# A change to a kernel

A Trainium2 kernel in raw Bass. Each change is traced through the code before it is run; then its result is given, and at the end why.

## The inputs

From the reference program:

~~~python
D_MODEL = 1024
BATCH = 1
SEQ = 256
DEPTH = 2
HEAD_DIM = 64
D_MIX = D_MODEL
NSA_HEADS = (D_MIX // 2) // HEAD_DIM
NSA_KV_HEADS = 2
NSA_GROUP = NSA_HEADS // NSA_KV_HEADS
CMP_LEN = 32
CMP_STRIDE = 16
CMP_HIDDEN = 256
SLC_BLOCK = 64
SLC_TOPK = 16
WINDOW = 512
WIN_BLOCK = 128
SEL_QBLOCK = 64
N_BRANCH = 3
CONV_CH = D_MIX // 4
CONV_K = 31
RET_HEADS = (D_MIX // 4) // HEAD_DIM
RET_CHUNK = 128
ROPE_BASE = 10000.0
D_FF = ((8 * D_MODEL // 3 + 255) // 256) * 256
N_EXPERTS = 8
TOP_K = 2
MOE_BLOCK = 256
NSA_Q_W = NSA_HEADS * HEAD_DIM
NSA_KV_W = NSA_KV_HEADS * HEAD_DIM
NSA_GATE_W = NSA_HEADS * N_BRANCH
RET_W = RET_HEADS * HEAD_DIM
IN_SPLITS = (NSA_Q_W, NSA_KV_W, NSA_KV_W, NSA_KV_W, NSA_KV_W, NSA_KV_W, NSA_KV_W, NSA_GATE_W, 2 * CONV_CH, RET_W, RET_W, RET_W, RET_W)
D_IN = NSA_Q_W + 6 * NSA_KV_W + NSA_GATE_W + 2 * CONV_CH + 4 * RET_W
NEG_INF = -1e30
FORCE_SCORE = 1e9
EPS = 1e-6
kernel_name = 'hybrid_nsa_conformer_retention_moe'
def setup_inputs(seed: int = 0) -> dict:
    key = jax.random.key(seed)
    ks = jax.random.split(key, 20)
    L = DEPTH
    ND = (DEPTH + 1) // 2
    NM = DEPTH // 2
    nrm = lambda k, shape, s: jax.random.normal(k, shape, jnp.float32) * s
    return {
        'x': nrm(ks[0], (BATCH, SEQ, D_MODEL), 1.0),
        'ln_attn': 1.0 + nrm(ks[1], (L, D_MODEL), 0.1),
        'w_in': nrm(ks[2], (L, D_MODEL, D_IN), D_MODEL ** -0.5),
        'cmp_pe': nrm(ks[3], (L, 2, CMP_LEN, HEAD_DIM), 0.1),
        'cmp_w1': nrm(ks[4], (L, 2, CMP_LEN * HEAD_DIM, CMP_HIDDEN), (CMP_LEN * HEAD_DIM) ** -0.5),
        'cmp_w2': nrm(ks[5], (L, 2, CMP_HIDDEN, HEAD_DIM), CMP_HIDDEN ** -0.5),
        'conv_w': nrm(ks[6], (L, CONV_K, CONV_CH), CONV_K ** -0.5),
        'conv_b': nrm(ks[7], (L, CONV_CH), 0.02),
        'conv_ln_g': 1.0 + nrm(ks[8], (L, CONV_CH), 0.1),
        'conv_ln_b': nrm(ks[9], (L, CONV_CH), 0.02),
        'conv_pw': nrm(ks[10], (L, CONV_CH, CONV_CH), CONV_CH ** -0.5),
        'ret_gn': 1.0 + nrm(ks[11], (L, RET_W), 0.1),
        'w_out': nrm(ks[12], (L, D_MIX, D_MODEL), D_MIX ** -0.5),
        'ln_ffn': 1.0 + nrm(ks[13], (L, D_MODEL), 0.1),
        'ffn_w13': nrm(ks[14], (ND, D_MODEL, 2 * D_FF), D_MODEL ** -0.5),
        'ffn_w2': nrm(ks[15], (ND, D_FF, D_MODEL), D_FF ** -0.5),
        'router': nrm(ks[16], (NM, D_MODEL, N_EXPERTS), D_MODEL ** -0.5),
        'moe_w13': nrm(ks[17], (NM, N_EXPERTS, D_MODEL, 2 * D_FF), D_MODEL ** -0.5),
        'moe_w2': nrm(ks[18], (NM, N_EXPERTS, D_FF, D_MODEL), D_FF ** -0.5),
        'ln_final': 1.0 + nrm(ks[19], (D_MODEL,), 0.1),
    }
def setup_inputs(seed=0):
    import zlib
    import numpy as np
    out = dict(_drawn_inputs(seed))
    spreads = {}
    factors = {'conv_ln_b': 3.084}
    for name, (base, spread) in spreads.items():
        noise = np.random.default_rng([zlib.crc32(name.encode()), seed]).standard_normal(out[name].shape)
        drawn = base * np.exp(spread * noise) if base else spread * noise
        out[name] = __import__('jax').numpy.asarray(drawn.astype(out[name].dtype))
    for name, factor in factors.items():
        out[name] = (out[name] * factor).astype(out[name].dtype)
    return out
~~~

## The kernel

This version passes the check below. Parts that the changes do not touch are left out, as marked.

~~~python
from contextlib import ExitStack
import numpy as np
import concourse.bass as bass
from concourse import mybir
F32 = mybir.dt.float32
F32R = mybir.dt.float32r
BF16 = mybir.dt.bfloat16
I32 = mybir.dt.int32
ALU = mybir.AluOpType
ACT = mybir.ActivationFunctionType
AX = mybir.AxisListType
P = 128
D = 1024
T = 256
NT = T // P
KD = D // P
DEPTH = 2
HD = 64
# ... lines 19 to 22 left out
CB = 16
CONV_CH, CONV_K = 256, 31
NC = CONV_CH // P
RET_HEADS = 4
D_FF = 2816
FC = 256
STEPS = D_FF // FC
# ... lines 30 to 35 left out
SLOTS = 3
SLOT = 6144
FFN_ITEM = KD * 2 * FC + (FC // P) * D
MIX_ITEMS = (KD * 768, KD * 768, KD * 536, KD * 768, 16 * CMP_HID + 2 * P, 16 * CMP_HID + 2 * HD + 2 * CONV_CH,
             KD * 512, KD * 512)
MIX_OFF = [sum(MIX_ITEMS[:n]) * P for n in range(len(MIX_ITEMS) + 1)]
# ... lines 42 to 44 left out
for _name, _n in (("ident", P), ("causal", P), ("cmp_add", NT * CB), ("cmp_keep", NT * CB), ("head_block", HEADS),
                  ("cos", NT * HD), ("sin", NT * HD), ("decay", RET_HEADS * T), ("before", P), ("ones", P),
                  ("slot", NT * P), ("earlier", EXPERTS * EXPERTS)):
# ... lines 48 to 52 left out
for _name, _n in (("ln_attn", KD), ("ln_ffn", KD), ("pe", 2 * 16), ("conv_w", NC * CONV_K), ("conv_b", NC),
                  ("conv_g", NC), ("conv_beta", NC), ("ret_gn", RET_HEADS * HD)):
    PARAMS[_name] = (PARAM_COLS, _n)
    PARAM_COLS += _n
UNITS = [(br, g, i, c, n) for br in range(2) for g in range(2) for i, c, n in ((0, 0, 4), (1, 0, 2), (1, 2, 2))]
CONV_PARTS = 16
# ... lines 59 to 75 stand in the diff
          11: [("out", 3), ("asum", 0), ("asum", 1), ("osum", 0), ("attn_sum", 0)]}
TAIL = [("osum", 1), ("pre", 0), ("out_rest", 0), ("attn_sum", 1), ("pre", 1), ("out_rest", 1), ("out_rest", 2), ("xT", 0),
        ("xT", 1), ("out_rest", 3), ("xT", 2), ("xT", 3)]
MIXER = [OPEN[l] + HEAD + [z for k in range(len(UNITS))
                           for z in [("probT", k)] + AHEAD.get(k, []) + [("score", k + 2)] * (k + 2 < len(UNITS)) +
                           BESIDE[k] + [("pv", k)]] + TAIL for l in range(DEPTH)]
EARLIER = (("stat", 0), ("nT", 0), ("stat", 1))
STATED = {("kcv", 1): 0}
PSUM_GROUPS = {"nT": 2, "q": 1, "ks": 1, "score": 1, "kcv": 1, "cg": 1, "ca": 1, "probT": 1, "vsw": 1, "pv": 1,
               "rqk": 1, "rvg": 1, "hid": 1, "hidT": 1, "cmpkv": 1, "retT": 1, "cscore": 2, "rets": 2,
               "cprobT": 1, "reto": 1, "cpv": 1, "convT": 1, "convB": 1, "attn_sum": 1, "conv_pw": 1, "retcat": 1, "out": 1,
               "xT": 1}
OUT_BANK = (4, 5, 6, 7)
# ... lines 89 to 100 left out
PIECE = 1024
UP = KD * 2 * FC // PIECE
# ... lines 103 to 120 left out
LOADS = ((2, 0, MIX_ITEMS[2]), (3, 0, MIX_ITEMS[3]), (1, 0, MIX_ITEMS[1]), (0, 0, MIX_ITEMS[0]), (4, 0, MIX_ITEMS[4]),
         (5, 0, W1V), (6, 0, MIX_ITEMS[6]), (7, 0, MIX_ITEMS[7]))
VW, RET, CONV, QK, W1K, W1VN, WO = range(7)
# ... lines 124 to 133 stand in the diff
    return 16 * (n // SLOTS + 1)
class Pass:
    def __init__(self, tiles, steps, q0, u0, n0):
        self.tiles, self.steps, self.q0, self.u0, self.n0 = tiles, steps, q0, u0, n0
    def up(self, J, p):
        return self.q0 + J * PIECES + p - DOWN * (J > 0)
    def down(self, J, c):
        return self.up(J + 1, UP if J < self.steps - 1 else 0) + c
    def end(self):
        return self.q0 + self.steps * PIECES
    def up_pair(self, J, h):
        return self.up(J, 2 * h) // 2
    def down_pair(self, J):
        return self.down(J, 0) // 2
    def unit(self, J, i=0):
# ... lines 149 to 151 left out
    def slot(self, J):
        return (self.n0 + J) % SLOTS
# ... lines 154 to 181 left out
def hybrid_trunk_kernel(nc, x_in, consts_in, params_in, mix_in, ffn_in, moe_in, router_in, final_in, out):
    with ExitStack() as ctx:
        def sb(name, shape, dt=F32):
            return ctx.enter_context(nc.sbuf_tensor(name, shape, dt))
        def sem(name):
            return ctx.enter_context(nc.semaphore(name))
        ps = ctx.enter_context(nc.psum_tensor("ps", [P, BANKS, 512], F32))
        cst = sb("cst", [P, CONST_COLS])
        ring_at = nc.sbuf_base
        ring = sb("ring", [P, SLOTS, SLOT])
        ringl = nc.alloc_sbuf_tensor_at("ringl", [P, SLOTS, SLOT], F32R, offset=ring_at)
# ... lines 193 to 200 left out
        stat = sb("stat", [P, 4, NT])
# ... lines 202 to 204 left out
        def arena_of(start, end):
            at = [start]
# ... lines 207 to 217 left out
        kT = early("kT", [P, 2, 2, T])
# ... lines 219 to 221 left out
        rqk = early("rqk", [P, NT, 2 * RET_HEADS, HD])
# ... lines 223 to 230 left out
        ro = mix("ro", [P, NT, RET_HEADS, HD])
# ... lines 232 to 237 left out
        hid = mix("hid", [P, 2, 2, 2 * CB])
# ... lines 239 to 279 left out
        whU, wlU = place("whU", [P, UP, PIECE]), place("wlU", [P, UP, PIECE])
        hTr = nc.alloc_sbuf_tensor_at("hTr", [P, KD, T], F32, offset=arena_at + 4 * place_at[0])
        hTh, hTl = place("hTh", [P, KD, T]), place("hTl", [P, KD, T])
# ... lines 283 to 286 left out
        gTlY = place("gTlY", [P, 1, FC // P, P])
        place_at[0] = EARLY_WORDS + 2 * NT * FC + 544
        pick = place("pick", [P, NT, 2 * P])
        gThX = nc.alloc_sbuf_tensor_at("gThX", [P, NT, FC // P, P], F32R, offset=arena_at + 4 * place_at[0])
        yeh = place("yeh", [P, 2, 512])
        gTlX = nc.alloc_sbuf_tensor_at("gTlX", [P, NT, FC // P, P], F32R, offset=arena_at + 4 * place_at[0])
        yel = place("yel", [P, 2, 512])
        ystage = [nc.alloc_sbuf_tensor_at(f"ystage{b}", [P, 2, 512], F32, offset=arena_at + 4 * (place_at[0] - 1024 * (2 - b)))
                  for b in range(2)]
        whD, wlD = place("whD", [P, DOWN, PIECE]), place("wlD", [P, DOWN, PIECE])
        gTh, gTl = place("gTh", [P, NT, FC // P, P]), place("gTl", [P, NT, FC // P, P])
        pickT = gTh[:, 1, :, :]
# ... lines 299 to 305 stand in the diff
        warm = sb("warm", [P, T], BF16)
        res = xn
        xrow = nc.alloc_sbuf_tensor_at("xrow", [P, NT, D], F32, offset=hT_at)
        xe = [nc.alloc_sbuf_tensor_at(f"xe{b}", [P, D], F32, offset=xn_at + 4 * D * b) for b in range(2)]
        ycomb = [nc.alloc_sbuf_tensor_at(f"ycomb{q}", [P, D], F32, offset=(hT_at, xn_at)[q // 2] + 4 * D * (q % 2))
# ... lines 311 to 320 left out
        slot_full = [sem(f"slot_full{s}") for s in range(SLOTS)]
        down_full = [sem(f"down_full{s}") for s in range(SLOTS)]
        s_x = [sem(f"s_x{i}") for i in range(NT)]
        s_ident = sem("s_ident")
        s_par = sem("s_par")
        s_half = sem("s_half")
# ... lines 327 to 355 left out
        s_hi = sem("s_hi")
        s_lo = sem("s_lo")
# ... lines 358 to 374 left out
        s_warm = sem("s_warm")
        s_mhT = sem("s_mhT")
        s_mhTl = sem("s_mhTl")
# ... lines 378 to 383 stand in the diff
        s_list = sem("s_list")
        s_idx = sem("s_idx")
        s_xrow = sem("s_xrow")
# ... lines 387 to 410 left out
        def bank(l, stage, k=0, j=0):
            return ps[:, GROUP[(l, stage, k, j)][0], :]
        def full(eng, l, stage, k=0, j=0):
            b, n = GROUP[(l, stage, k, j)]
            eng.wait_ge(bank_full[b], n)
        def freed(eng, l, stage, k=0, j=0):
            b, n = GROUP[(l, stage, k, j)]
            eng.wait_ge(bank_free[b], n)
        def is_full(ins, l, stage, k=0, j=0):
            ins.then_inc(bank_full[GROUP[(l, stage, k, j)][0]], 1)
        def is_free(ins, l, stage, k=0, j=0):
            ins.then_inc(bank_free[GROUP[(l, stage, k, j)][0]], 1)
# ... lines 423 to 429 stand in the diff
            return slice(None), i, slice(h * 512, (h + 1) * 512)
        def wh_down(f, J, c):
            return whU[:, c, :] if J == f.steps - 1 else whD[:, c, :]
        def wl_down(f, J):
            return wlU[:, 0:DOWN, :] if J == f.steps - 1 else wlD[:]
# ... lines 435 to 446 left out
        def _(sp):
            def retired(n, up_only):
                if n < 0:
                    return
                f, at = occupant(n)
                if f is None and at[1] == VW:
                    sp.wait_ge(s_rk, at[0] + 1)
                elif f is None:
                    full(sp, at[0], *LAST_READ[at[1]])
                elif up_only:
                    sp.wait_ge(s_lo, f.up_pair(at, 1) + 1)
                else:
                    sp.wait_ge(s_lo, f.down_pair(at) + 1)
            def mix_words(l, m, a, b):
# ... lines 461 to 466 stand in the diff
                words = LOADS[m][2] - LOADS[m][1]
# ... lines 468 to 473 stand in the diff
                    src = mix_in[l, MIX_OFF[5]:MIX_OFF[6]].rearrange("(p n) -> p n", p=P)
                    sp.dma_start(item(l, m)[:, words:words + PW], src[:, W1V:W1V + PW]).then_inc(s_pw, 16)
            def up_words(f, J, src):
                n = f.load(J)
                retired(n - SLOTS, True)
                w = slice(0, UP * PIECE)
                sp.dma_start(ring[:, f.slot(J), w], src[J][:, w]).then_inc(slot_full[f.slot(J)], 16)
            def down_words(f, J, src):
                n = f.load(J)
                retired(n - SLOTS, False)
                w = slice(UP * PIECE, FFN_ITEM)
                sp.dma_start(ring[:, f.slot(J), w], src[J][:, w]).then_inc(down_full[f.slot(J)], 16)
            def ffn_items(f, src):
                for J in range(f.steps):
                    up_words(f, J, src)
                    if J > 0:
                        down_words(f, J - 1, src)
# ... lines 491 to 500 stand in the diff
                    if l == 0 and m == 3:
                        sp.dma_start(router[:], router_in).then_inc(s_late, 16)
                        sp.dma_start(gfin[:], final_in).then_inc(s_late, 16)
# ... lines 504 to 507 left out
            sp.wait_ge(s_over, 1)
            more = sp.value_load(over[0:1, 0:1], min_val=0, max_val=1)
            with sp.If(more > 0):
                ffn_items(MOE[1], moe_in)
            for i in range(NT):
                for h in range(2):
                    sp.wait_ge(s_res, 2 * i + h + 1)
                    sp.dma_start(out[i * P:(i + 1) * P, h * 512:(h + 1) * 512], res[half_of(i, h)]).then_inc(s_out, 16)
            sp.wait_ge(s_out, 2 * NT * 16)
        @block.tensor
        def _(pe):
# ... lines 519 to 527 left out
            def landed(l, m):
                n = mix_load(l, m)
                pe.wait_ge(slot_full[n % SLOTS], filled(n))
            def weights(l, m, width):
                return item(l, m)[:, 0:KD * width].rearrange("p (k n) -> p k n", k=KD)
            def split_ready(l, n):
                pe.wait_ge(s_mlo, len(SPLITS) * l + n + 1)
            def width_major(o, l, n, half):
# ... lines 536 to 548 stand in the diff
                for k in range(KD):
                    if m == VW and l == 0 and k == KD // 2:
                        landed(l, m)
                    last = mm(o, hT[:, k, i * P:(i + 1) * P], w[:, k, col:col + n], k == 0, k == KD - 1)
                return last
            def keep_busy(o, n):
                for _ in range(n):
                    mm(o[:, 0:T], warm[:, 0:P], warm[:], True, True)
# ... lines 557 to 581 left out
            def mixer(l):
                for stage, k in MIXER[l]:
# ... lines 584 to 610 left out
                    elif stage == "vsw":
# ... lines 612 to 614 left out
                        if l == 0:
                            pe.wait_ge(s_half, 16)
                        else:
                            landed(l, VW)
                        is_full(token_major(o[:, 0:280], l, VW, 536, k, 0, 280), l, stage, k)
                    elif stage == "rqk":
# ... lines 621 to 624 left out
                        if k:
                            last.then_inc(s_rk, 1)
                    elif stage == "rqk_end":
# ... lines 628 to 634 stand in the diff
                        for half in range(2):
                            freed(pe, l, "nT", k, half)
                        is_full(token_major(begin(l, stage, k), l, RET, 768, k, 256, 512), l, stage, k)
                    elif stage == "score":
# ... lines 639 to 641 left out
                        if k == 0:
                            freed(pe, l, "ks")
# ... lines 644 to 821 left out
            def three(o, ah, al, bh, bl, first, final):
                mm(o, ah, bh, first, False)
                mm(o, ah, bl, False, False)
                return mm(o, al, bh, False, final)
            def up(f, J, p, half=0, only=None):
                pe.wait_ge(s_lo, f.up_pair(J, p // 2) + 1)
                for i in range(f.tiles) if only is None else (only,):
                    if f is DENSE and J == 0:
                        pe.wait_ge(s_hTl, 2 * i + p // 2 + 1)
                    t = slice((half + i) * P, (half + i + 1) * P)
                    for h in range(2):
                        k = 2 * p + h
                        w = slice(h * 512, (h + 1) * 512)
                        last = three(ps[:, up_bank(f, J, i), :], hTh[:, k, t], hTl[:, k, t], whU[:, p, w], wlU[:, p, w],
                                     k == 0, k == KD - 1)
                if only != 0:
                    last.then_inc(s_piece, 1)
# ... lines 839 to 844 left out
            def down_part(f, J, i, c, n):
                pe.wait_ge(s_lo, f.down_pair(J) + 1)
# ... lines 847 to 1005 left out
        def _(act):
            A = nc.scalar.activation
            def square(n, i, h):
                A(xn[half_of(i, h)], x[half_of(i, h)], ACT.Square, accum_out=stat[:, h, i:i + 1]).then_inc(s_ss, 1)
            def root(n, i):
# ... lines 1011 to 1013 left out
                A(stat[:, 0, i:i + 1], stat[:, 1, i:i + 1], ACT.Ln, bias=stat[:, 2, i:i + 1], scale=1.0 / D)\
                    .then_inc(s_log, 1)
                act.wait_ge(s_log, logs + 1)
                A(stat[:, 3, i:i + 1], stat[:, 0, i:i + 1], ACT.Exp, scale=-0.5).then_inc(s_root, 1)
            def inverse_root(o, var, logs):
                A(var, var, ACT.Ln).then_inc(s_log, 1)
                act.wait_ge(s_log, logs + 1)
                return A(o, var, ACT.Exp, scale=-0.5)
            def mixer(l):
                for stage, k in MIXER[l]:
                    if l and (stage, k) in EARLIER:
                        continue
                    if stage == "stat":
                        act.wait_ge(s_x[k], 16)
# ... lines 1028 to 1030 left out
                    elif stage == "split":
                        t = slice(k * P, (k + 1) * P)
                        for half in range(2):
                            freed(act, l, "nT", k, half)
                            c = slice(4 * half, 4 * half + 4)
# ... lines 1036 to 1057 stand in the diff
                        for i in range(NT):
                            freed(act, l, "vsw", i)
                        A(gates[:], gates[:], ACT.Sigmoid).then_inc(s_gates, 1)
                        act.preload_act_table_set(LOG_EXP)
                    elif stage == "vsw":
                        full(act, l, stage, k)
                        o = bank(l, stage, k)
                        A(vv[:, k, :, :, :].rearrange("p b g d -> p (b g d)"), o[:, 0:256], ACT.Copy)
                        is_free(A(gates[:, k, :, :].rearrange("p h b -> p (h b)"), o[:, 256:280], ACT.Copy),
                                l, stage, k)
                    elif stage == "rvg":
                        full(act, l, stage, k)
# ... lines 1070 to 1158 left out
                    elif stage == "xT" and l:
                        i, h = divmod(k, 2)
                        if h:
                            act.wait_ge(s_root, NT * 3 + i + 1)
                            A(xh[:, i, :], x[:, i, :], ACT.Copy, scale=stat[:, 3, i:i + 1]).then_inc(s_xh, 1)
                    elif stage == "xT" and l == 0:
# ... lines 1165 to 1167 left out
                        A(hTh[z], hT[z], ACT.Copy).then_inc(s_hTh, 1)
            def hi_up(f, J, p):
                if p == 0:
                    act.wait_ge(slot_full[f.slot(J)], filled(f.load(J)))
                if J:
                    act.wait_ge(s_piece, f.up(J - 1, p) + 1)
                elif f.q0:
                    act.wait_ge(s_piece, f.q0)
                A(whU[:, p, :], ring[:, f.slot(J), p * PIECE:(p + 1) * PIECE], ACT.Copy).then_inc(s_hi, 1)
            def hi_down(f, J, c):
                if c == 0:
                    act.wait_ge(down_full[f.slot(J)], down_filled(f.load(J)))
                if J == f.steps - 1:
                    act.wait_ge(s_piece, f.up(J, c) + 1)
# ... lines 1182 to 1185 left out
                A(wh_down(f, J, c), ring[:, f.slot(J), (UP + c) * PIECE:(UP + c + 1) * PIECE], ACT.Copy)\
                    .then_inc(s_hi, 1)
            def hidden(f, J):
                act.wait_ge(s_piece, f.up(J, UP - 1) + 1)
                for i in range(f.tiles):
                    A(silu[:, i, :], ps[:, up_bank(f, J, i), 0:FC], ACT.Silu,
                      scale=stat[:, 3, i:i + 1] if f is DENSE else 1.0).then_inc(s_silu, 1)
# ... lines 1193 to 1197 left out
            def dense():
# ... lines 1199 to 1207 left out
                for J in range(STEPS):
# ... lines 1209 to 1219 left out
                    else:
                        hi_down(DENSE, J, 0)
                        hi_down(DENSE, J, 1)
                        hidden(DENSE, J)
                act.preload_act_table_set(LOG_EXP)
                turned(DENSE, STEPS - 1)
                for i in range(NT):
                    for h in range(2):
                        act.wait_ge(s_dense, 2 * i + h + 1)
                        square(2, i, h)
                    root(2, i)
            def picked(ex):
                t = slice(ex * P, (ex + 1) * P)
                for c in range(KD):
# ... lines 1234 to 1236 left out
                    last = A(hTh[:, c, t], ps[:, GATHER[c // 2], a:a + P], ACT.Copy,
# ... lines 1238 to 1250 left out
            def rows_out(i):
                act.wait_ge(s_gather, UP)
                A(xrow[:, i, :], x[:, i, :], ACT.Copy, scale=stat[:, 3, i:i + 1]).then_inc(s_xrow, 1)
                act.wait_ge(s_xrow, i + 1)
                act.dma_start(xrows[i * P:(i + 1) * P, :], xrow[:, i, :]).then_inc(s_xst, 16)
            def summed(f, rnd, e):
# ... lines 1257 to 1260 left out
                for n in range(2):
                    A(ystage[k % 2][:, n, :], ps[:, 4 + n, :], ACT.Copy).then_inc(s_yev, 1)
# ... lines 1263 to 1265 left out
            def experts(rnd):
# ... lines 1267 to 1273 left out
                for J in range(ROUND):
# ... lines 1275 to 1296 left out
                    if J == TURN_AT:
                        act.wait_ge(s_spt, rnd + 1)
                        A(pickT, ps[:, LIST, 0:T].rearrange("p (i t) -> p i t", i=NT), ACT.Copy).then_inc(s_sptc, 1)
# ... lines 1300 to 1305 left out
            def final(rnd):
# ... lines 1307 to 1310 left out
                A(yeh[:, 0, :], ps[:, 4, :], ACT.Copy).then_inc(s_yeh, 1)
                act.wait_ge(s_piece, f.end())
                A(yeh[:, 1, :], ps[:, 5, :], ACT.Copy).then_inc(s_yeh, 1)
# ... lines 1314 to 1338 left out
        def _(dve):
# ... lines 1340 to 1351 left out
            def normed(n, i):
                rooted(n, i)
                V.tensor_scalar(xn[:, i, :], x[:, i, :], stat[:, 3, i:i + 1], None, ALU.mult).then_inc(s_xn, 1)
# ... lines 1355 to 1363 left out
            def conv_part(l, part):
# ... lines 1365 to 1367 left out
                for k in taps:
                    for c in range(NC):
# ... lines 1370 to 1375 left out
                        else:
                            ins = V.scalar_tensor_tensor(out=o, in0=win, scalar=w[:, c, k:k + 1],
                                                         in1=cacc[:, (CONV_K - k) % 2, c, :], op0=ALU.mult,
                                                         op1=ALU.add)
                        if k == CONV_K - 1:
                            if c == NC - 1:
                                ins.then_inc(s_conv, 1)
                        else:
                            ins.then_inc(v_done, 1)
                            made[0] += 1
            def mixer(l):
                for stage, k in MIXER[l]:
                    if l and (stage, k) in EARLIER:
                        continue
                    if stage == "stat":
                        mean_square(0, k)
                        normed(0, k)
                    elif stage == "nT":
# ... lines 1394 to 1400 left out
                    elif stage == "split":
                        dve.wait_ge(s_mhT, NT * l + k + 1)
                        t = slice(k * P, (k + 1) * P)
                        for half in range(2):
                            c = slice(4 * half, 4 * half + 4)
                            last = V.tensor_tensor(hTl[:, c, t], hT[:, c, t], hTh[:, c, t].bitcast(F32), ALU.subtract)
# ... lines 1407 to 1421 stand in the diff
                        full(dve, l, stage)
                        src = bank(l, stage).rearrange("p (v c j r) -> p v j c r", v=2, c=CB, j=8, r=2)
                        pe_ = param(l, "pe").rearrange("p (v h j) -> p v h j", v=2, h=2)
                        for g in range(2):
                            for r in range(2):
                                for hi in range(2):
                                    lo = r * HD
                                    for v in range(2):
                                        last = V.tensor_tensor(
                                            blocks[lo:lo + HD, v, hi, :, g, 0:NBLK],
                                            src[g * HD:(g + 1) * HD, v, :, hi:hi + NBLK, r],
# ... lines 1433 to 1485 left out
                    elif stage == "cscore":
# ... lines 1487 to 1500 left out
                        V.tensor_tensor(cs2[:].rearrange("p i h c -> p (i h) c"), c3, spread(st[:, 0, :], 2, CB),
                                        ALU.subtract).then_inc(s_cs2, 1)
# ... lines 1503 to 1513 left out
                    elif stage == "rets":
                        n = T - k * P
                        for b in range(2):
                            full(dve, l, stage, k, b)
                            dec = const("decay").rearrange("p (u b t) -> p u b t", u=2, b=2)[:, :, b, 0:n]
# ... lines 1519 to 1530 stand in the diff
                        link(V.tensor_reduce(st[:, 0, :], r3, AX.X, ALU.add))
                        link(V.tensor_scalar(st[:, 1, :], st[:, 0, :], 1.0 / HD, None, ALU.mult))
                        link(V.tensor_tensor(r3, r3, spread(st[:, 1, :], 2, HD), ALU.subtract))
# ... lines 1534 to 1537 left out
                    elif stage == "retnorm":
                        r3 = ro[:].rearrange("p i h d -> p (i h) d")
                        q3 = rsq.rearrange("p i h d -> p (i h) d")
                        st = rst[:].rearrange("p s i h -> p s (i h)")
                        gn = param(l, "ret_gn").rearrange("p (h d) -> p h d", h=RET_HEADS)
# ... lines 1543 to 1553 left out
                        is_free(V.tensor_tensor(cln[:], o, spread(clst[:, 1, :], 2, CONV_CH), ALU.subtract), l, "convT")
# ... lines 1555 to 1582 left out
                    elif stage == "xT":
# ... lines 1584 to 1586 left out
                        z = (slice(None), slice(4 * h, 4 * h + 4), slice(i * P, (i + 1) * P))
                        is_free(V.tensor_tensor((hTr if l else hT)[z], bank(l, stage, k).rearrange("p (c t) -> p c t", c=4),
                                                spread(gain[:, 4 * h:4 * h + 4], 2, P), ALU.mult), l, stage, k)
                        if l == 0:
                            dve.wait_ge(s_hTh, k + 1)
                            V.tensor_tensor(hTl[z], hT[z], hTh[z].bitcast(F32), ALU.subtract).then_inc(s_hTl, 1)
# ... lines 1593 to 1595 left out
                                token_low(0)
            def token_low(i):
                dve.wait_ge(s_xh, i + 1)
# ... lines 1599 to 1604 stand in the diff
                V.tensor_tensor(wlU[:, w, :], raw, whU[:, w, :].bitcast(F32), ALU.subtract).then_inc(s_lo, 1)
            def lo_down(f, J):
                dve.wait_ge(s_hi, f.down(J, DOWN - 1) + 1)
                raw = ring[:, f.slot(J), UP * PIECE:FFN_ITEM].rearrange("p (r n) -> p r n", r=DOWN)
                high = whU[:, 0:DOWN, :] if J == f.steps - 1 else whD[:]
                V.tensor_tensor(wl_down(f, J), raw, high.bitcast(F32), ALU.subtract).then_inc(s_lo, 1)
            def hidden(f, J):
                for i in range(f.tiles):
                    dve.wait_ge(s_silu, f.unit(J, i) + 1)
                    o = ps[:, up_bank(f, J, i), FC:2 * FC]
                    if f is DENSE:
                        ins = V.scalar_tensor_tensor(out=gated[:, i, :], in0=o, scalar=stat[:, 3, i:i + 1],
                                                     in1=silu[:, i, :], op0=ALU.mult, op1=ALU.mult)
                    else:
                        ins = V.tensor_tensor(gated[:, i, :], o, silu[:, i, :], ALU.mult)
                    ins.then_inc(s_gated, 1)
            def turned(f, J):
                for i in range(f.tiles):
                    dve.wait_ge(s_gTh, f.unit(J, i) + 1)
                    V.tensor_tensor(g_low(f, J, i), ps[:, up_bank(f, J, i), 0:FC].rearrange("p (c t) -> p c t", c=DOWN),
                                    g_high(f, J, i).bitcast(F32), ALU.subtract).then_inc(s_gTl, 1)
            def dense():
# ... lines 1627 to 1629 left out
                for J in range(STEPS):
# ... lines 1631 to 1633 left out
                        lo_up(DENSE, J + 1, 0)
                    hidden(DENSE, J)
                    if J < STEPS - 1:
                        lo_up(DENSE, J + 1, 1)
                    lo_down(DENSE, J)
                turned(DENSE, STEPS - 1)
                def summed(i, n):
                    dve.wait_ge(s_ysum, 2 * i + n + 1)
                    V.tensor_tensor(x[half_of(i, n)], ps[:, 4 + 2 * i + n, :], x[half_of(i, n)], ALU.add)\
                        .then_inc(s_dense, 1)
                summed(0, 0)
                summed(0, 1)
# ... lines 1646 to 1652 left out
            def routing():
# ... lines 1654 to 1672 left out
                for i in range(NT):
                    V.tensor_scalar(rwork[:, 0, i, :], logit[:, i, :], rmax[:, 0, i:i + 1], stat[:, 3, i:i + 1],
                                    ALU.subtract, ALU.mult).then_inc(s_m1, 1)
# ... lines 1676 to 1819 left out
            V.tensor_copy(beforeb[:], const("before"))
            V.tensor_copy(onesb[:], const("ones"))
            link(V.tensor_reduce(cmx[:], const("before"), AX.X, ALU.add))
# ... lines 1823 to 1844 left out
        def _(pool):
# ... lines 1846 to 1852 left out
            for l in range(DEPTH):
                if l:
                    pool.wait_ge(s_ysum, 2 * NT)
                for g in range(2):
                    G.memset(kT[(1 - g) * HD:(2 - g) * HD, g, :, :], 0.0).then_inc(s_kzero, 1)
# ... lines 1858 to 1911 left out
def _layout(a):
    f = {n: np.asarray(v) for n, v in a.items()}
    q = [np.r_[c * HD:(c + 1) * HD, (4 + c) * HD:(5 + c) * HD] for c in range(HPG)]
    at = lambda s, n: np.arange(s, s + n)
    kc, vc, ks, vs, kw, vw = (at(512 + n * 128, 128) for n in range(6))
    gl, conv = at(1280, 24), at(1304, 512)
# ... lines 1918 to 1938 left out
    def ffn(w13, w2):
        n = w13.shape[0]
        up = w13.reshape(n, KD, P, 2, STEPS, FC).transpose(0, 4, 2, 1, 3, 5).reshape(n, STEPS, P, -1)
# ... lines 1942 to 1960 left out
~~~

## The check

Each version is built for the chip and then run in the instruction-level simulator with its race detector on. The run must end, and the outputs must be finite and agree with the reference within bounds. A version can fail by a data race, a semaphore race, a deadlock, NaN or inf, wrong values, a read of memory that it has not written, or a refusal by the build. The simulator fills memory that was never written with NaN and refuses most reads of bytes that still belong to an earlier tile.

## Change 1, to the kernel above

~~~diff
--- before.py
+++ after.py
@@ -59,17 +59,16 @@
 def conv(a, b):
     return [("conv", n) for n in range(a, b)]
 OPEN = ([("stat", 0), ("nT", 0), ("busy", 0), ("stat", 1), ("split", 0), ("nT", 1), ("split", 1), ("piece", 0), ("vsw", 0),
-         ("vsw", 1), ("rqk", 0), ("rqk", 1), ("rvg", 0), ("piece", 1), ("piece", 2), ("piece", 3), ("rvg", 1), ("cg", 0),
-         ("piece", 4), ("ca", 0), ("piece", 5)] + conv(0, 1) + [("piece", 6)] + conv(1, 2),
+         ("piece", 1), ("vsw", 1), ("piece", 2), ("rqk", 0), ("rqk", 1), ("cg", 0), ("piece", 3), ("ca", 0)] + conv(0, 3) +
+        [("piece", 4), ("rvg", 0)] + conv(3, 4) + [("piece", 5), ("rvg", 1)] + conv(4, 5) + [("piece", 6)] + conv(5, 6),
         [("stat", 0), ("nT", 0), ("stat", 1), ("split", 0), ("piece", 0), ("vsw", 0), ("nT", 1), ("split", 1), ("piece", 1),
-         ("piece", 2), ("piece", 3), ("rvg", 0), ("vsw", 1), ("rqk", 0), ("rqk", 1), ("piece", 4), ("cg", 0), ("piece", 5),
-         ("ca", 0)] + conv(0, 1) + [("piece", 6)] + conv(1, 2) + [("rvg", 1)])
-HEAD = [("rqk_end", 0)] + conv(2, 3) + [("rqk_end", 1)] + conv(3, 4) + [("piece", 7), ("q", 0), ("retT", 0)] + conv(4, 6) + \
-       [("q", 1), ("retT", 1)] + conv(6, 8) + [("ks", 0)] + conv(8, 10) + [("kcv", 0), ("score", 0), ("score", 1), ("kcv", 1)]
+         ("piece", 2), ("piece", 3), ("rvg", 0), ("cg", 0), ("piece", 4), ("ca", 0)] + conv(0, 1) + [("piece", 5), ("vsw", 1)] +
+        conv(1, 4) + [("rqk", 0), ("rqk", 1), ("piece", 6)] + conv(4, 6) + [("rvg", 1)])
+HEAD = [("rqk_end", 0)] + conv(6, 7) + [("rqk_end", 1)] + conv(7, 8) + [("piece", 7), ("q", 0), ("retT", 0)] + conv(8, 10) + \
+       [("q", 1), ("retT", 1)] + conv(10, 12) + [("ks", 0)] + conv(12, 13) + [("kcv", 0), ("score", 0), ("score", 1), ("kcv", 1)]
 AHEAD = {6: [("convB", 0), ("hidT", 0), ("hidT", 1), ("rsilu", 0), ("rroot", 0)], 8: [("retcat", 0)]}
-BESIDE = {0: [("rets", 0)] + conv(10, 12), 1: [("rets", 1)] + conv(12, 14), 2: [("hid", 0)] + conv(14, 16),
-          3: [("reto", 0), ("convT", 0)], 4: [("cnorm", 0), ("croot", 0), ("hid", 1)],
-          5: [("cnorm", 1), ("retnorm", 0)],
+BESIDE = {0: [("rets", 0)] + conv(13, 15), 1: [("rets", 1)] + conv(15, 16), 2: [("reto", 0), ("convT", 0)],
+          3: [("hid", 0), ("cnorm", 0)], 4: [("croot", 0), ("hid", 1), ("retnorm", 0)], 5: [("cnorm", 1)],
           6: [("retnorm", 1)], 7: [("cmpkv", 0), ("conv_pw", 0)],
           8: [("cscore", 0), ("out", 0)], 9: [("out", 1)],
           10: [("cprobT", 0), ("out", 2), ("cpv", 0), ("cpv", 1)],
@@ -124,10 +123,11 @@
 LAST_READ = (None, ("rqk", 1, 0), ("kcv", 0, 0), ("ks", 0, 0), ("cmpkv", 0, 0), ("cmpkv", 0, 0),
              ("out", 2, 0), ("out", 3, 0))
 LAYER_LOADS = len(LOADS) + STEPS
-SPLITS = ((VW, 536, 280, "rqk", 1), (CONV, 768, 512, "cg", 0), (CONV, 768, 256, "ca", 0), (RET, 768, 0, "rqk", 1),
-          (QK, 768, 0, "q", 0), (QK, 768, 256, "q", 1), (QK, 768, 512, "ks", 0), (CONV, 768, 0, "kcv", 0))
+SPLITS = ((VW, 536, 280), (CONV, 768, 512), (CONV, 768, 256), (RET, 768, 0), (QK, 768, 0), (QK, 768, 256), (QK, 768, 512),
+          (CONV, 768, 0))
 RQK_K, CG, CA, RQK_Q, Q0, Q1, KS, KCV = range(8)
-HOMES = 4
+HOME = (0, 1, 2, 3, 1, 2, 0, 3)
+HELD = {4: ("cg", 0), 5: ("ca", 0), 7: ("rqk", 1)}
 def mix_load(l, m):
     return l * LAYER_LOADS + m
 def filled(n):
@@ -299,7 +299,7 @@
         xh = nc.alloc_sbuf_tensor_at("xh", [P, NT, D], F32R, offset=hT_at)
         xl = nc.alloc_sbuf_tensor_at("xl", [P, NT, D], F32R, offset=xn_at)
         home_at = (arena_at + 4 * 6144, arena_at + 4 * mix_at["catT"], arena_at + 4 * mix_at["rp0"], xn_at)
-        whM = [nc.alloc_sbuf_tensor_at(f"whM{h}", [P, KD, FC], F32R, offset=home_at[h]) for h in range(HOMES)]
+        whM = [nc.alloc_sbuf_tensor_at(f"whM{h}", [P, KD, FC], F32R, offset=home_at[h]) for h in range(4)]
         beforeb = sb("beforeb", [P, P], BF16)
         onesb = sb("onesb", [P, P], BF16)
         selb = sb("selb", [P, NT, EXPERTS], BF16)
@@ -378,6 +378,7 @@
         s_mhi = sem("s_mhi")
         s_mlo = sem("s_mlo")
         s_rk = sem("s_rk")
+        s_conv_in = [sem(f"s_conv_in{h}") for h in range(2)]
         s_gather = sem("s_gather")
         s_xeh = sem("s_xeh")
         s_xel = sem("s_xel")
@@ -423,7 +424,7 @@
         def item(l, m):
             return ring[:, mix_load(l, m) % SLOTS, :]
         def piece_of(buf, l, n):
-            m, width, col = SPLITS[n][:3]
+            m, width, col = SPLITS[n]
             w = buf[:, mix_load(l, m) % SLOTS, 0:KD * width].rearrange("p (k n) -> p k n", k=KD)
             return w[:, :, col:col + FC]
         def half_of(i, h):
@@ -461,6 +462,10 @@
                 part, first, last = LOADS[m]
                 src = mix_in[l, MIX_OFF[part]:MIX_OFF[part + 1]].rearrange("(p n) -> p n", p=P)
                 return sp.dma_start(item(l, m)[:, a:b], src[:, first + a:first + b])
+            def conv_columns(a, b):
+                src = mix_in[0, MIX_OFF[LOADS[CONV][0]]:MIX_OFF[LOADS[CONV][0] + 1]].rearrange("(p k n) -> p k n", p=P, k=KD)
+                dst = item(0, CONV)[:, 0:KD * 768].rearrange("p (k n) -> p k n", k=KD)
+                return sp.dma_start(dst[:, :, a:b], src[:, :, a:b])
             def mix_item(l, m):
                 n = mix_load(l, m)
                 retired(n - SLOTS, False)
@@ -468,6 +473,8 @@
                 if n == 0:
                     mix_words(l, m, 0, words // 2).then_inc(s_half, 16)
                     mix_words(l, m, words // 2, words).then_inc(slot_full[n % SLOTS], 16)
+                elif n == CONV:
+                    conv_columns(0, FC).then_inc(slot_full[n % SLOTS], 16)
                 else:
                     mix_words(l, m, 0, words).then_inc(slot_full[n % SLOTS], 16)
                 if m == WO:
@@ -491,10 +498,13 @@
                 down_words(f, f.steps - 1, src)
             sp.dma_start(x[:, 0, :], x_in[0:P, :]).then_inc(s_x[0], 16)
             sp.dma_start(cst[:, 0:EARLY], consts_in[:, 0:EARLY]).then_inc(s_ident, 16)
+            sp.dma_start(x[:, 1, :], x_in[P:2 * P, :]).then_inc(s_x[1], 16)
             sp.dma_start(par[:], params_in).then_inc(s_par, 16)
-            sp.dma_start(x[:, 1, :], x_in[P:2 * P, :]).then_inc(s_x[1], 16)
             for l in range(DEPTH):
                 for m in range(len(LOADS)):
+                    if l == 0 and m == RET:
+                        conv_columns(2 * FC, 3 * FC).then_inc(s_conv_in[0], 16)
+                        conv_columns(FC, 2 * FC).then_inc(s_conv_in[1], 16)
                     mix_item(l, m)
                     if l == 0 and m == 2:
                         sp.dma_start(cst[:, EARLY:], consts_in[:, EARLY:]).then_inc(s_const, 16)
@@ -536,13 +546,13 @@
                 w = slice(half * P, (half + 1) * P)
                 low = piece_of(ringl, l, n)
                 for k in range(KD):
-                    last = three(o, whM[n % HOMES][:, k, w], low[:, k, w], hTh[:, k, :], hTl[:, k, :], k == 0, k == KD - 1)
+                    last = three(o, whM[HOME[n]][:, k, w], low[:, k, w], hTh[:, k, :], hTl[:, k, :], k == 0, k == KD - 1)
                 return last
             def split_major(o, l, n, i):
                 low = piece_of(ringl, l, n)
                 t = slice(i * P, (i + 1) * P)
                 for k in range(KD):
-                    last = three(o, hTh[:, k, t], hTl[:, k, t], whM[n % HOMES][:, k, :], low[:, k, :], k == 0, k == KD - 1)
+                    last = three(o, hTh[:, k, t], hTl[:, k, t], whM[HOME[n]][:, k, :], low[:, k, :], k == 0, k == KD - 1)
                 return last
             def token_major(o, l, m, width, i, col, n):
                 w = weights(l, m, width)
@@ -628,7 +638,7 @@
                         split_ready(l, RQK_Q)
                         is_full(split_major(bank(l, "rqk", k)[:, 0:256], l, RQK_Q, k), l, "rqk", k)
                     elif stage == "busy":
-                        keep_busy(ps[:, 0, :], 20)
+                        keep_busy(ps[:, 0, :], 14)
                     elif stage == "rvg":
                         if k == 0:
                             landed(l, RET)
@@ -1036,22 +1046,34 @@
                             last = A(hTh[:, c, t], hT[:, c, t], ACT.Copy)
                         last.then_inc(s_mhT, 1)
                     elif stage == "piece":
-                        m, width, col, reader, at = SPLITS[k]
+                        m = SPLITS[k][0]
                         n = mix_load(l, m)
-                        act.wait_ge(slot_full[n % SLOTS], filled(n))
+                        if l == 0 and k in (CG, CA):
+                            act.wait_ge(s_conv_in[k == CA], 16)
+                        else:
+                            act.wait_ge(slot_full[n % SLOTS], filled(n))
                         if l == 0 and m == VW:
                             act.wait_ge(s_half, 16)
-                        if k == HOMES:
+                        if k == KS:
                             act.wait_ge(s_rk, l + 1)
-                        elif k > HOMES:
-                            full(act, l, SPLITS[k - HOMES][3], SPLITS[k - HOMES][4])
+                        elif k in HELD:
+                            full(act, l, *HELD[k])
                         elif k == RQK_Q:
                             full(act, l, "nT", NT - 1, 1)
-                        A(whM[k % HOMES][:], piece_of(ring, l, k), ACT.Copy).then_inc(s_mhi, 1)
+                        A(whM[HOME[k]][:], piece_of(ring, l, k), ACT.Copy).then_inc(s_mhi, 1)
                     elif stage == "q":
                         full(act, l, stage, k)
                         is_free(A(qT[:, 2 * k:2 * k + 2, :], bank(l, stage, k).rearrange("p (c t) -> p c t", c=2),
                                   ACT.Copy), l, stage, k)
+                    elif stage == "ks":
+                        full(act, l, stage)
+                        for g in range(2):
+                            z = slice(g * HD, (g + 1) * HD)
+                            last = A(kT[z, g, :, :], bank(l, stage)[z, :].rearrange("p (c t) -> p c t", c=2), ACT.Copy)
+                        is_free(last, l, stage)
+                    elif stage == "reto":
+                        full(act, l, stage)
+                        is_free(A(ro[:].rearrange("p i h d -> p (i h d)"), bank(l, stage), ACT.Copy), l, stage)
                     elif stage == "cg":
                         full(act, l, stage)
                         is_free(A(sig[:], bank(l, stage).rearrange("p (c t) -> p c t", c=NC), ACT.Sigmoid), l, stage)
@@ -1407,15 +1429,8 @@
                         last.then_inc(s_mhTl, 1)
                     elif stage == "piece":
                         dve.wait_ge(s_mhi, len(SPLITS) * l + k + 1)
-                        V.tensor_tensor(piece_of(ringl, l, k), piece_of(ring, l, k), whM[k % HOMES][:].bitcast(F32),
+                        V.tensor_tensor(piece_of(ringl, l, k), piece_of(ring, l, k), whM[HOME[k]][:].bitcast(F32),
                                         ALU.subtract).then_inc(s_mlo, 1)
-                    elif stage == "ks":
-                        full(dve, l, stage)
-                        for g in range(2):
-                            z = slice(g * HD, (g + 1) * HD)
-                            last = V.tensor_copy(kT[z, g, :, :],
-                                                 bank(l, stage)[z, :].rearrange("p (c t) -> p c t", c=2))
-                        is_free(last, l, stage)
                     elif stage == "kcv":
                         if k == 0:
                             continue
@@ -1519,12 +1534,8 @@
                             dst = (rp0 if k == 0 else rp1)[:].rearrange("p (u b) t -> p u b t", b=2)[:, :, b, :]
                             o = bank(l, stage, k, b)[:, 0:2 * n].rearrange("p (u t) -> p u t", u=2)
                             is_free(V.tensor_tensor(dst, o, dec, ALU.mult), l, stage, k, b)
-                    elif stage == "reto":
-                        full(dve, l, stage)
-                        o = bank(l, stage).rearrange("p (i h d) -> p i h d", i=NT, h=RET_HEADS)
-                        is_free(V.tensor_copy(ro[:], o), l, stage)
-                        freed(dve, l, stage)
                     elif stage == "retnorm" and k == 0:
+                        freed(dve, l, "reto")
                         r3 = ro[:].rearrange("p i h d -> p (i h) d")
                         q3 = rsq.rearrange("p i h d -> p (i h) d")
                         st = rst[:].rearrange("p s i h -> p s (i h)")
@@ -1599,6 +1610,13 @@
                 V.scalar_tensor_tensor(out=xl[:, i, :], in0=x[:, i, :], scalar=stat[:, 3, i:i + 1],
                                        in1=xh[:, i, :].bitcast(F32), op0=ALU.mult, op1=ALU.subtract).then_inc(s_xl, 1)
             def lo_up(f, J, h):
+                if J == 1 and h == 0:
+                    for p in range(2):
+                        dve.wait_ge(s_hi, f.up(J, p) + 1)
+                        last = V.tensor_tensor(wlU[:, p, :], ring[:, f.slot(J), p * PIECE:(p + 1) * PIECE],
+                                               whU[:, p, :].bitcast(F32), ALU.subtract)
+                    last.then_inc(s_lo, 1)
+                    return
                 w = slice(2 * h, 2 * h + 2)
                 dve.wait_ge(s_hi, f.up(J, 2 * h + 1) + 1)
                 raw = ring[:, f.slot(J), 2 * h * PIECE:(2 * h + 2) * PIECE].rearrange("p (r n) -> p r n", r=2)
~~~

### Trace

1. The diff, hunk by hunk.
 - `OPEN`, `HEAD`, `BESIDE`: the stage order that PE, ACT and DVE walk, for both layers.
 - `SPLITS` loses its reader fields. `HOMES` becomes `HOME = (0, 1, 2, 3, 1, 2, 0, 3)` plus `HELD`.
 - `whM`: still four buffers. New semaphores `s_conv_in[0..1]`. `piece_of` unpacks three fields.
 - SP: `conv_columns` loads layer 0's CONV item in three column ranges, two before RET. The `x[:, 1, :]` and `par` loads swap.
 - PE: `whM[HOME[n]]`, and `keep_busy` 14 instead of 20.
 - ACT: new waits for `piece`; it takes over `ks` (writes `kT`) and `reto` (writes `ro`).
 - DVE: loses `ks` and `reto`; `retnorm` 0 waits `freed(dve, l, "reto")`.
 - `lo_up`: a per-piece form for J == 1, h == 0.

2. Piece order. Do `s_mhi` and `s_mlo` still count pieces by index? `OPEN[0]` holds pieces 0 to 6 in order, `OPEN[1]` does too, and `HEAD` holds piece 7. ACT increments `s_mhi` once each and DVE waits `len(SPLITS) * l + k + 1`, so the counts match the indices.

3. Home reuse. Piece 4 (Q0) takes home 1 from piece 1 (CG) and waits `full(act, l, "cg", 0)`. Piece 5 takes home 2 from CA and waits for `ca`. Piece 6 (KS) takes home 0 from RQK_K and waits `act.wait_ge(s_rk, l + 1)`, which PE signals on `rqk` 1. Piece 7 takes home 3 from RQK_Q and waits for `rqk` 1, filled at `rqk_end` 1. In both layers each producer stage stands before the piece that waits on it. DVE's own read of the old home precedes its `s_mlo`, and PE waits for that before reading. What else shares home 0's bytes cannot be formed from the printed lines.

4. CONV columns in layer 0. Item n = 2 lies in slot 2, which has no earlier occupant. `conv_columns(512, 768)` raises `s_conv_in[0]`, and CG reads column 512. `conv_columns(256, 512)` raises `s_conv_in[1]`, and CA reads column 256 under index `k == CA`, which is 1. Columns 0 to 255 raise `slot_full[2]` to 16, and KCV (piece 7) waits for that. Each range has its own count. The Trainium skill's DMA page says that only the full 16 means all the data has landed, and no two of these transfers share a semaphore before its wait. This closes.

5. Layer 1 loads. Piece 4 now stands before `rqk` in `OPEN[1]`. Can it ever land? QK of layer 1 is n = 22; `retired(19)` meets layer 1's VW and SP waits `s_rk` for 2. PE raises that at `rqk` 1, after `vsw` 1. ACT would stand at piece 4 meanwhile, so PE must reach `rqk` 1 without later ACT work. PE needs banks for `ca`, `vsw` 1 and two `rqk` groups; the bank assignment is left out. The printed PE lines do not show all its waits on this stretch, so this stays open, not a finding.

6. ACT waits in the `cg` stage. The hunk ends with
 `is_free(A(sig[:], bank(l, stage)..., ACT.Sigmoid), l, stage)`
 under `elif stage == "cg":`. The old side of that hunk covers lines 1036 to 1057, and the kernel listing resumes directly after with
 `for i in range(NT): freed(act, l, "vsw", i)`
 and `A(gates[:], gates[:], ACT.Sigmoid).then_inc(s_gates, 1)`. These lines are therefore still the body of `cg`, with no condition on the layer. ACT in `cg` waits until both `vsw` groups have been freed.

7. Who frees `vsw`? ACT itself: stage `vsw` copies `vv` and then runs `is_free(A(gates[:, k, ...], o[:, 256:280], ACT.Copy), l, stage, k)`. The wait can therefore only be met if `vsw` 1 stands before `cg` in ACT's list.
 - Layer 0, new: `vsw` 0, piece 1, `vsw` 1, piece 2, `rqk` 0, `rqk` 1, `cg`. Both are freed before; this runs.
 - Layer 1, old: `rvg` 0, `vsw` 1, `rqk` 0, `rqk` 1, piece 4, `cg`. This runs.
 - Layer 1, new: piece 3, `rvg` 0, `cg`, piece 4, `ca`, `conv(0, 1)`, piece 5, `vsw` 1. `vsw` 1 comes after `cg`.

8. Could the wait be met some other way? `freed` waits `bank_free[b] >= n` for the bank and number in `GROUP[(1, "vsw", 1, 0)]`, a key that includes the layer, so layer 0's release is another group. The numbering lines are left out, but `is_full` and `is_free` add 1 per group to a per-bank count, and the printed waits use n as that group's own ordinal. A later group's release cannot stand in, because it would have to follow `vsw` 1 in the same bank. `EARLIER` names only `stat` 0, `nT` 0 and `stat` 1, so `vsw` 1 is not taken early either. ACT executes its instructions in order, so it stops at the `freed` for i = 1. PE may fill the `vsw` 1 bank, but only ACT's later copy releases it. The wait can never be met, on any schedule.

9. What stops next: ACT never issues piece 4, DVE waits on `s_mhi` for it, and the run cannot end. Step 5's chain is not reached by ACT, which halts one stage sooner.

10. `ks` on ACT. Partitions 0 to 63 and 64 to 127 go to `kT[z, g]`; the Pool memset covers the other half for each g, so the writes are disjoint. Both copies wait `full`, and PE's `score` 0 waits `freed(pe, l, "ks")`, now raised by ACT's last copy. This closes.

11. `reto` on ACT. It copies 512 words from one bank into `ro` (2 * 4 * 64 = 512). DVE's first read, `retnorm` 0 in `BESIDE[4]`, waits `freed(dve, l, "reto")`, and `reto` stands in `BESIDE[2]`. `rsq`'s bytes are left out, so `retnorm` 0 moving ahead of `cnorm` 1 cannot be checked there.

12. `lo_up` at J = 1, h = 0. Two subtractions wait `f.up(J, p) + 1` each, and one increment of `s_lo` follows on the second. PE's `f.up_pair` count still sees one increment per pair. Both run on DVE, which the Trainium skill describes as a strict FIFO engine; the second starts after the first, with the increment on its completion. No fault is seen.

13. Weighing. Layer 0 and the dense FFN should run through, with no certain fault in the printed lines. In layer 1, ACT's `cg` stage waits for `vsw` 1, which ACT releases only several stages later. That is a self-wait, certain on every schedule and met before any open question in layer 1. The forecast is a deadlock.

Verdict before the run: it deadlocks (chance of passing: 4 in 100).

### Result

The version deadlocked.

~~~text
DeadlockException: Deadlock detected!
simulate(): machine quiescent with 43 timeline(s) still parked — deadlock:
  core 0 I-13749: parked on SemWait { wait: SyncWait { sync_type: semaphore, id: 110, ant_name: Some("bank_free2"), wait_mode: sem_ge_imm, wait_value: Some(15), wait_reg: None }, receive_overhead_ns: 8 }
  core 0 I-163: parked on SemWait { wait: SyncWait { sync_type: semaphore, id: 103, ant_name: Some("bank_full3"), wait_mode: sem_ge_imm, wait_value: Some(16), wait_reg: None }, receive_overhead_ns: 0 }
  core 0 I-18107: parked on SemWait { wait: SyncWait { sync_type: semaphore, id: 178, ant_name: Some("s_mhi"), wait_mode: sem_ge_imm, wait_value: Some(13), wait_reg: None }, receive_overhead_ns: 7 }
  core 0 I-20695: parked on SemWait { wait: SyncWait { sync_type: semaphore, id: 189, ant_name: Some("s_xst"), wait_mode: sem_ge_imm, wait_value: Some(32), wait_reg: None }, receive_overhead_ns: 8 }
  core 0 I-3217: parked on SemWait { wait: SyncWait { sync_type: semaphore, id: 179, ant_name: Some("s_mlo"), wait_mode: sem_ge_imm, wait_value: Some(13), wait_reg: None }, receive_overhead_ns: 29 }
[cut]
~~~

## Trying a fix

Steps 6 to 9 found it: `bank_free2` at 15 is likely ACT's `freed` for layer 1's `vsw` 1. `s_mhi` at 13 is DVE's wait for piece 4, `s_mlo` at 13 PE's. The gate sigmoid belongs after ACT's `vsw` 1, with stage and bank order kept.

~~~diff
--- before.py
+++ after.py
@@ -1078,8 +1078,6 @@
                         full(act, l, stage)
                         is_free(A(sig[:], bank(l, stage).rearrange("p (c t) -> p c t", c=NC), ACT.Sigmoid), l, stage)
-                        for i in range(NT):
-                            freed(act, l, "vsw", i)
-                        A(gates[:], gates[:], ACT.Sigmoid).then_inc(s_gates, 1)
-                        act.preload_act_table_set(LOG_EXP)
+                        if l == 0:
+                            act.preload_act_table_set(LOG_EXP)
                     elif stage == "vsw":
                         full(act, l, stage, k)
@@ -1088,4 +1086,10 @@
                         is_free(A(gates[:, k, :, :].rearrange("p h b -> p (h b)"), o[:, 256:280], ACT.Copy),
                                 l, stage, k)
+                        if k == NT - 1:
+                            for i in range(NT):
+                                freed(act, l, "vsw", i)
+                            A(gates[:], gates[:], ACT.Sigmoid).then_inc(s_gates, 1)
+                            if l:
+                                act.preload_act_table_set(LOG_EXP)
                     elif stage == "rvg":
                         full(act, l, stage, k)
~~~

Both releases now precede the waits in ACT's own order, and `s_gates` still rises once per layer. PE's `s_mlo` wait for piece 4 stands at `q` 0, so PE had already passed `vsw` 1 and both `rqk` groups, which settles step 5 favourably. The remaining risks are a left-out reader of `s_gates` before `vsw` 1, or a later fault such as the `rsq` bytes of step 11. A pass is more likely than not. Chance of passing: 77 in 100.

The patched version passed the check.

The pass confirms that moving the gates' sigmoid into ACT's `vsw` 1 ends the deadlock; the patched version was not run on a chip. The patch cures the fault and keeps change 1's stage lists. In layer 0 the sigmoid also moves, from `cg` up to `vsw` 1, which that layer did not need. Placing `("vsw", 1)` before `("cg", 0)` in `OPEN[1]` is another place, at the price of part of the new order. The tries guessed that `bank_free2` was ACT's wait, since the bank map is left out. The forecast's place for PE, `q` 0, likewise rests on left-out lines.

## Why change 1 failed

The deciding rule is from the code: one engine's list must not hold a wait before the only release that can meet it. The old `OPEN[1]` kept `("vsw", 1)` ahead of `("cg", 0)`, and that order alone protected the wait. The Trainium skill calls ScalarE's queue strict FIFO, so a chip would hang as well (not run).

The trace in hindsight. The forecast was right. Steps 6 and 7 decided it, and both hold. Step 8 rested in part on the left-out bank numbering; the failing run fits it without naming the stage, and the passing run bears it out.

Step 5's doubt is settled for the simulator: the patched version leaves change 1's stage order as it is and runs to the end. Step 13's view that layer 0 runs through is borne out by a wait value of 13, beyond layer 0's 8 pieces. The doubts on home 0's bytes in step 3 and on `rsq` in step 11 are answered by the patched version too: it changes neither place and passes the race detector.

To carry over. When a stage list walked in order by several engines is rearranged, check each engine's waits inside a stage against the stages where that same engine makes the release, for every layer's list separately.
